# A change to a kernel

A Trainium2 kernel in raw Bass. Each change is traced through the code before it is run; then its result is given, and at the end why.

## The inputs

From the reference program:

~~~python
D_MODEL = 1024
BATCH = 1
SEQ = 512
DEPTH = 2
DA_HEADS = 4
DA_QK_DIM = 64
DA_V_DIM = 2 * DA_QK_DIM
DA_QK_WIDTH = DA_HEADS * 2 * DA_QK_DIM
DA_WIDTH = DA_HEADS * DA_V_DIM
ROPE_THETA = 500000.0
ROT_DIM = DA_QK_DIM // 4
Q_BLOCK = 128
HG_HEADS = 4
HG_K_DIM = 128
HG_V_DIM = 128
HG_K_WIDTH = HG_HEADS * HG_K_DIM
HG_V_WIDTH = HG_HEADS * HG_V_DIM
HG_CHUNK = 64
FFN_HIDDEN = -(-8 * D_MODEL // (3 * 256)) * 256
NORM_EPS = 1e-6
IN_SIZES = (DA_QK_WIDTH, DA_QK_WIDTH, DA_WIDTH,
            HG_K_WIDTH, HG_K_WIDTH, HG_K_WIDTH, HG_V_WIDTH, HG_V_WIDTH,
            D_MODEL, D_MODEL)
IN_WIDTH = sum(IN_SIZES)
DEPTH_2 = 1
N_Q_HEADS = 8
N_KV_HEADS = 2
HEAD_DIM = 64
Q_GROUP = N_Q_HEADS // N_KV_HEADS
ATTN_WIDTH = N_Q_HEADS * HEAD_DIM
KV_WIDTH = N_KV_HEADS * HEAD_DIM
WINDOW = 128
BLOCK = 128
N_BUCKETS = 32
MAX_DISTANCE = 128
NEG_INF = -1e30
SSM_WIDTH = D_MODEL // 2
SSM_GROUP = 16
SSM_GROUPS = SSM_WIDTH // SSM_GROUP
SSM_STATE = 64
DT_MIN = 1e-3
def setup_inputs(seed=0):
    out = dict(first_inputs(seed))
    for name, value in second_inputs(seed + 1).items():
        if name != "x":
            out[name + "_2"] = value
    return out
def setup_inputs(seed=0):
    import zlib
    import numpy as np
    out = dict(_drawn_inputs(seed))
    spreads = {}
    factors = {'da_norm': 3.727,
     'hg_norm': 6.02,
     'ffn_norm': 2.699,
     'sinks_2': 8.0,
     'lam_re_2': 64.0,
     'b_re_2': 3.062,
     'b_im_2': 3.071,
     'c_re_2': 3.086,
     'c_im_2': 3.091}
    for name, (base, spread) in spreads.items():
        noise = np.random.default_rng([zlib.crc32(name.encode()), seed]).standard_normal(out[name].shape)
        drawn = base * np.exp(spread * noise) if base else spread * noise
        out[name] = __import__('jax').numpy.asarray(drawn.astype(out[name].dtype))
    for name, factor in factors.items():
        out[name] = (out[name] * factor).astype(out[name].dtype)
    return out
~~~

## The kernel

This version passes the check below. Parts that the changes do not touch are left out, as marked.

~~~python
import math
from contextlib import ExitStack
import numpy as np
import concourse.bass as bass
from concourse import mybir
F32 = mybir.dt.float32
F32R = mybir.dt.float32r
I32 = mybir.dt.int32
U8 = mybir.dt.uint8
ALU = mybir.AluOpType
ACT = mybir.ActivationFunctionType
AX = mybir.AxisListType
ds = bass.ds
P = 128
D = 1024
S = 512
KD = D // P
TB = S // P
DEPTH = 2
HEADS = 4
BW = HEADS * P
FT = -(-8 * D // (3 * 256)) * 2
EPS = 1e-6
UC = 256
UNIT = KD * UC
C_AQ, C_AK, C_AV, C_BQ, C_BFF, C_BFB, C_BI, C_BG, C_GA, C_GB = (
    0, 512, 1024, 1536, 2048, 2560, 3072, 3584, 4096, 5120)
WIN_RUNS = [(C_BFF, 2), (C_BQ, 1), (C_BI, 1), (C_AQ, 3), (C_GA, 4), (C_BG, 1)]
U_BFF, U_BQ, U_BI, U_ATT, U_GATES, U_BG, U_WA, U_WB, U_WO, U_GU, U_DN, U_LAYER = (
    0, 2, 3, 4, 7, 11, 12, 13, 14, 16, 27, 33)
J_WA, J_WB, J_WO, J_GU, J_DN, J_LAYER = 12, 14, 16, 18, 29, 31
QH, KVH, HD = 8, 2, 64
D_FF = 4 * D
GROUPS, GC, NS = 32, 16, 64
PAIRS = GROUPS // 2
CT = 8
CH = S // CT
NEG = -1e30
U_SECOND = 27
C2_Q, C2_K, C2_V, C2_U, C2_GA, C2_GB = 0, 512, 640, 768, 1280, 2304
TWO_PI = 2 * math.pi
PI_HI = 6.28125
PI_MID = float(np.float32(np.floor((TWO_PI - PI_HI) * 2**21) / 2**21))
PI_LO = float(np.float32(TWO_PI - PI_HI - PI_MID))
GELU = 2 * math.sqrt(2 / math.pi)
ROUND = 1.5 * 2**23
PI_MAX = 3.1415925
R_ATTN, R_FFN, R_DA, R_HG, R_LB, R_FINAL, R_PRE2, R_POST2, R_MPRE2, R_ALL = (
    0, 16, 32, 40, 48, 64, 72, 80, 88, 96)
L_NEXT, L_FFN, L_DA, L_HG, L_LB, L_OMLB, L_NLAM, L_ALL = 0, 8, 16, 20, 24, 32, 40, 41
KB = 1024
class Signal:
    def __init__(self, sem, per_layer=0, credit=0):
        self.sem, self.per, self.credit = sem, per_layer, credit
    def at(self, layer, k):
        return layer * self.per + (k + self.credit)
def step(m, s, k):
    return m + (s + k) // 2, (s + k) % 2
def lam_init(layer):
    return 0.8 - 0.6 * math.exp(-0.3 * layer)
def t5_bucket(d, buckets=32, most=128):
    exact = buckets // 2
    if d < exact:
        return d
    f = np.float32(np.log(np.float32(d) / np.float32(exact))) / np.float32(math.log(most / exact))
    return min(exact + int(np.float32(f) * np.float32(buckets - exact)), buckets - 1)
def build_kernel(nc, io):
    with ExitStack() as ctx:
        build_in(nc, io, ctx)
def build_in(nc, io, ctx):
    def sb(name, shape, dt=F32):
        return ctx.enter_context(nc.sbuf_tensor(name, shape, dt))
    def sem(name, per_layer=0, credit=0):
        return Signal(ctx.enter_context(nc.semaphore(name)), per_layer, credit)
    xT = sb("xT", [P, KD, S])
    h_hi_at = nc.sbuf_base
    h_hi = sb("h_hi", [P, KD, S], F32R)
    h_lo_at = nc.sbuf_base
    h_lo = sb("h_lo", [P, KD, S], F32R)
    raw = sb("raw", [P, 2, UNIT])
    w_hi = sb("w_hi", [P, 2, UNIT], F32R)
    w_lo = sb("w_lo", [P, 2, UNIT], F32R)
    ARENA = 107 * KB
# ... lines 84 to 89 left out
    par = sb("par", [P, R_ALL])
# ... lines 91 to 106 left out
    st2 = sb("st2", [P, 6, 4])
    def at(name, kb, shape, dt=F32):
        n = 4 * int(np.prod(shape[1:])) if dt != U8 else int(np.prod(shape[1:]))
        assert kb * KB + n <= ARENA, name
        return nc.alloc_sbuf_tensor_at(name, shape, dt, offset=base + int(kb * KB))
    rms = at("rms", 104, [P, S])
    sq = at("sq", 88, [P, 6, S])
# ... lines 114 to 121 left out
    par_rows = at("par_rows", 16, [R_ALL, P])
# ... lines 123 to 128 left out
    QQ = at("QQ", 0, [P, 4, HEADS, S])
# ... lines 130 to 175 left out
    U = at("U", 60, [P, GROUPS, CH])
# ... lines 177 to 210 left out
    t5_dram = nc.dram_tensor("t5_dram", (QH, 3 * P), F32, kind="Internal").ap()
    psG = ctx.enter_context(nc.psum_tensor("psG", [P, 4, S], F32))
    psH = ctx.enter_context(nc.psum_tensor("psH", [P, 4, S], F32))
    DNORMS = 2
    NT = 2 * KD + HEADS
    raw_in = [sem("raw_in0"), sem("raw_in1")]
    hi_done = sem("hi_done")
    lo_done = sem("lo_done", credit=2)
# ... lines 219 to 221 left out
    ld_par, ld_misc = sem("ld_par"), sem("ld_misc")
    consts = sem("consts")
    setup = sem("setup")
    setup_pe = sem("setup_pe")
    setup_act = sem("setup_act")
    x_tr = sem("x_tr")
    x_cp = sem("x_cp")
# ... lines 229 to 238 left out
    n_hi = sem("n_hi", NT)
    n_lo = sem("n_lo", NT)
# ... lines 241 to 278 left out
    block = ctx.enter_context(nc.Block())
    def w_src(m, s, src, eng):
        eng.wait_ge(lo_done.sem, m * 2 + (s + 1))
        k, c = src.shape[1], src.shape[2]
        dst = raw[:, s, 0:k * c].rearrange("p (k c) -> p k c", k=k)
        for half in (slice(0, 64), slice(64, P)):
            eng.dma_start(dst[half], src[half]).then_inc(raw_in[s].sem, 16)
    def split_hi(act, m, s):
        act.wait_ge(raw_in[s].sem, m * 32 + 32)
        act.wait_ge(tick.sem, m * 4 + (2 * s + 2))
        act.copy(w_hi[:, s, :], raw[:, s, :]).then_inc(hi_done.sem, 1)
    def T(m, s, half):
        return m * 4 + (2 * s + 1 + half + tick.credit)
    def triple(pe, out, a_hi, a_lo, b_hi, b_lo, first, last):
        pe.matmul(out, a_hi, b_hi, start=first, stop=False)
        pe.matmul(out, a_hi, b_lo, start=False, stop=False)
        return pe.matmul(out, a_lo, b_hi, start=False, stop=last)
    def unit_ready(pe, m, s):
        pe.wait_ge(lo_done.sem, m * 2 + (s + 1 + lo_done.credit))
    def bank_ready(pe, jm, b):
        pe.wait_ge(psum_free[b].sem, jm + 1)
    def pe_feature(pe, m, s, jm, b, x_hi, x_lo, k_wait=None, tiles=(0, 1), by_tile=False):
        if 0 in tiles:
            unit_ready(pe, m, s)
            bank_ready(pe, jm, b)
        wh = w_hi[:, s, :].rearrange("p (k c) -> p k c", k=KD)
        wl = w_lo[:, s, :].rearrange("p (k c) -> p k c", k=KD)
        if by_tile:
            for k in range(KD):
                k_wait(k)
                for j in tiles:
                    c = slice(j * P, (j + 1) * P)
                    mm = triple(pe, psG[:, 2 * b + j, :], wh[:, k, c], wl[:, k, c], x_hi[:, k, :], x_lo[:, k, :],
                                k == 0, k == KD - 1)
                    if k == KD - 1:
                        mm.then_inc(tick.sem, 1)
            return
        for j in tiles:
            for k in range(KD):
                if k_wait is not None and j == 0:
                    k_wait(k)
                c = slice(j * P, (j + 1) * P)
                mm = triple(pe, psG[:, 2 * b + j, :], wh[:, k, c], wl[:, k, c], x_hi[:, k, :], x_lo[:, k, :],
                            k == 0, k == KD - 1)
            mm.then_inc(tick.sem, 1)
    def pe_token(pe, m, s, jm, halves=(0, 1)):
# ... lines 325 to 352 left out
    def slot(pair, buf):
        at_pair = 1 if pair == 3 and buf.shape[1] == 6 else pair
        return slice(2 * at_pair, 2 * at_pair + 2)
    def square_pair(act, layer, i, pair, src, buf):
        two = slice(2 * pair, 2 * pair + 2)
        if pair == 3 and buf.shape[1] == 6:
            act.wait_ge(d_early.sem, d_early.at(layer, i + 1))
        act.activation(buf[:, slot(pair, buf), :], src[:, two, :], ACT.Square).then_inc(d_sq.sem, 1)
    def fold(dve, layer, i, pair, buf):
        dve.wait_ge(d_sq.sem, d_sq.at(layer, 4 * i + pair + 1))
        mm = dve.tensor_tensor(buf[:, 0:2, :], buf[:, 0:2, :], buf[:, slot(pair, buf), :], ALU.add)
        if pair == 1:
            mm.then_inc(d_early.sem, 1)
        dve.drain()
        if pair == 3:
            dve.tensor_tensor(buf[:, 0, :], buf[:, 0, :], buf[:, 1, :], ALU.add).then_inc(d_fold.sem, 1)
    def weigh(dve, pair):
# ... lines 370 to 380 left out
        if pair == 3:
            mm.then_inc(d_fold.sem, 1)
    def sum_pe(pe, layer, i, buf, bank=0):
        pe.wait_ge(d_fold.sem, d_fold.at(layer, i + 1))
        pe.matmul(psH[:, bank, :], ones[:, 0:1].broadcast_to([P, P]), buf[:, 0, :], start=True, stop=True)\
          .then_inc(d_ss.sem, 1)
    def rms_act(act, layer, i):
        act.wait_ge(d_ss.sem, d_ss.at(layer, i + 1))
        act.activation(rms[:, :], psH[:, 0, :], ACT.Sqrt, scale=1.0 / D, bias=eps_ap).then_inc(d_sd.sem, 1)
    def inverse_rms(dve, layer, i):
        dve.wait_ge(d_sd.sem, d_sd.at(layer, i + 1))
        dve.reciprocal(rms[:, :], rms[:, :])
        dve.drain()
    def gained_hi(act, layer, t0, k, src, gain):
        act.activation(h_hi[:, k, :], src[:, k, :], ACT.Copy, scale=gain[:, k:k + 1]).then_inc(n_hi.sem, 1)
    def gained_lo(dve, layer, t0, k, src, gain):
        dve.wait_ge(n_hi.sem, n_hi.at(layer, t0 + k + 1))
        dve.scalar_tensor_tensor(out=h_lo[:, k, :], in0=src[:, k, :], scalar=gain[:, k:k + 1],
                                 in1=h_hi[:, k, :].bitcast(F32), op0=ALU.mult, op1=ALU.subtract)\
           .then_inc(n_lo.sem, 1)
    def columns_pe(pe, row, cut, at_col):
        for t in range(TB):
            mm = pe.matmul(psH[:, 1, at_col + 2 * t:at_col + 2 * t + 2], cut(row[0:1, :], t), ones[0:1, 0:2],
                           start=True, stop=True)
        return mm
    def in_order(row, t):
        return row[:, t * P:(t + 1) * P]
    def in_fours(row, t):
        return row.rearrange("p (m i) -> p i m", i=4)[:, t]
    def columns_copy(act, dst, at_col):
        return act.copy(dst[:, :], psH[:, 1, at_col:at_col + 2 * TB].rearrange("p (t two) -> p t two", two=2)[:, :, 0])
    def split_act(act, layer, tmp, hi, n):
        for k in range(n):
            act.wait_ge(n_tmp.sem, n_tmp.at(layer, k + 1))
            act.copy(hi(k), tmp[:, k, :]).then_inc(n_hi.sem, 1)
    def split_dve(dve, layer, t0, src, tmp, gain, scale, hi, lo, n):
        for k in range(n + 1):
            if k < n:
                dve.scalar_tensor_tensor(out=tmp[:, k, :], in0=src[:, k, :], scalar=gain[:, k:k + 1],
                                         in1=scale(k), op0=ALU.mult, op1=ALU.mult).then_inc(n_tmp.sem, 1)
            if k > 0:
                dve.wait_ge(n_hi.sem, n_hi.at(layer, t0 + k))
                dve.tensor_tensor(lo(k - 1), tmp[:, k - 1, :], hi(k - 1).bitcast(F32), ALU.subtract)\
                   .then_inc(n_lo.sem, 1)
    def heads_act(act, layer):
        act.activation(sq_a[:, :, :], oa[:, :, :], ACT.Square)
        act.activation(sq_b[:, :, :], ob[:, :, :], ACT.Square).then_inc(n_sq.sem, 1)
        act.wait_ge(n_ss.sem, n_ss.at(layer, 1))
        act.activation(hrm[0:2 * HEADS, :], psH[0:2 * HEADS, 0, :], ACT.Sqrt, scale=1.0 / P,
                       bias=eps_ap[0:2 * HEADS, :]).then_inc(n_sd.sem, 1)
    def heads_sum_pe(pe, layer):
        pe.wait_ge(n_sq.sem, n_sq.at(layer, 1))
        for n in range(2 * HEADS):
            mm = pe.matmul(psH[0:2 * HEADS, 0, :], one_hot[:, 2 * HEADS - n:4 * HEADS - n],
                           (sq_a, sq_b)[n // HEADS][:, n % HEADS, :], start=n == 0, stop=n == 2 * HEADS - 1)
        mm.then_inc(n_ss.sem, 1)
    def heads_inverse(dve, layer):
        dve.wait_ge(n_sd.sem, n_sd.at(layer, 1))
        dve.reciprocal(hrm[0:2 * HEADS, :], hrm[0:2 * HEADS, :])
        dve.drain()
        dve.tensor_copy(hr_parts[0:2 * HEADS, :], hrm[0:2 * HEADS, :])
        dve.drain()
        dve.tensor_tensor(hr_parts[32:32 + 2 * HEADS, :], hrm[0:2 * HEADS, :], hr_parts[0:2 * HEADS, :].bitcast(F32),
                          ALU.subtract).then_inc(n_rs.sem, 1)
    PARTS = 32 + 2 * HEADS
    def heads_spread_pe(pe, layer, b):
        if b == 0:
            pe.wait_ge(n_rs.sem, n_rs.at(layer, 1))
        else:
            pe.wait_ge(n_tmp.sem, n_tmp.at(layer, HEADS))
        for a in range(HEADS):
            n = b * HEADS + a
            mm = pe.matmul(psH[:, a, :], two_hot[0:PARTS, n:n + 1].broadcast_to([PARTS, P]), hr_parts[0:PARTS, :],
                           start=True, stop=True)
        mm.then_inc(n_rb.sem, 1)
    eps_ap = small[:, 48:49]
    T_ATTN, T_DA, T_FFN = 0, KD, KD + HEADS
    def halves(x, h):
        return x[:, :, :].rearrange("p a (n two i) -> p (a n) two i", two=2, i=h)
    def totals(level):
        n = HEADS * S >> level
        t = Tx if level % 2 == 0 else Ty
        return t[:, :, 0:n]
    ALL_PAIRS = DEPTH * U_LAYER + U_SECOND
# ... lines 465 to 488 left out
    def level_mix(act, layer, lv):
        if lv == 1:
            act.wait_ge(lev_mm.sem, lev_mm.at(layer, 1))
        else:
            act.wait_ge(lev_k.sem, lev_k.at(layer, lv - 1))
            act.wait_ge(lev_mm.sem, lev_mm.at(layer, lv))
        i = 1 << (lv - 1)
        act.copy(halves(k_mix, i)[:, :, 0, :], halves(Kf, i)[:, :, 0, :])
        act.copy(halves(k_mix, i)[:, :, 1, :], halves(Kb, i)[:, :, 1, :]).then_inc(mix_cp.sem, 1)
    def mixed_q(a, blk, i):
        both = QQ[:, 0, a, blk * P:(blk + 1) * P]
        return bass.AP(both.tensor, both.offset,
                       [[both.ap[0][0], P], [2 * i, P // (2 * i)], [2 * HEADS * S + i, 2], [1, i]])
# ... lines 502 to 515 left out
    def level_copy(dve, layer, lv):
        if lv:
            dve.memset(small[:, 63:64], 0.0)
        for a in range(HEADS):
            if lv == 0:
                mm = dve.tensor_copy(s_diag[:, a, :], psH[:, a, :])
            else:
                m = masks[:, lv - 1:lv, :].broadcast_to([P, TB, P])
                mm = dve.copy_predicated(s_diag[:, a, :].rearrange("p (b t) -> p b t", b=TB), m,
                                         psH[:, a, :].rearrange("p (b t) -> p b t", b=TB))
        mm.then_inc(lev_cp.sem, 1)
        dve.wait_ge(lev_cp.sem, lev_cp.at(layer, lv + 1))
    def blk(x, a, j):
        return x[:, a, j * P:(j + 1) * P]
    def mate_pe(pe, layer):
        pe.wait_ge(lev_up.sem, lev_up.at(layer, 9))
        pe.wait_ge(lev_cp.sem, lev_cp.at(layer, 8))
        for a in range(HEADS):
            for s in range(TB):
                k, q = (Kf, Qf) if s % 2 == 0 else (Kb, Qb)
                mm = pe.matmul(psH[:, a, s * P:(s + 1) * P], blk(k, a, s), blk(q, a, s ^ 1), start=True, stop=True)
        mm.then_inc(lev_mm.sem, 1)
# ... lines 538 to 583 left out
    def qk_pe(pe, layer):
        for n, x in enumerate((a_q, a_k)):
            pe.wait_ge(rope_d.sem, rope_d.at(layer, n + 1))
            for a in range(HEADS):
                i = n * HEADS + a
                if not n and a >= 2:
                    pe.wait_ge(av_cp.sem, av_cp.at(layer, a + 1))
                if n:
                    pe.wait_ge(qk_cp.sem, qk_cp.at(layer, i - 3))
                for t in range(TB):
                    mm = pe.transpose(psH[:, a, t * P:(t + 1) * P], x[:, t, a * P:(a + 1) * P], ident[:, :])
                mm.then_inc(qk_tr.sem, 1)
    def qk_act(act, layer):
        for i in range(2 * HEADS):
            act.wait_ge(qk_tr.sem, qk_tr.at(layer, i + 1))
            if i < HEADS:
                act.activation(qT[:, i, :], psH[:, i, :], ACT.Copy, scale=64 ** -0.5).then_inc(qk_cp.sem, 1)
            else:
                act.copy(kT[:, i - HEADS, :], psH[:, i - HEADS, :]).then_inc(qk_cp.sem, 1)
    STEPS = HEADS * TB
    def attention_pe(pe, layer):
        um, jm = layer * U_LAYER, layer * J_LAYER
# ... lines 606 to 695 left out
    def reduce_angle(dve, out, ang, k, cosine):
# ... lines 697 to 707 left out
            dve.tensor_scalar(out, out, math.pi / 2, None, ALU.add)
            dve.drain()
        return dve.tensor_scalar(out, out, PI_MAX, -PI_MAX, ALU.min, ALU.max)
    def setup_pool(pool):
        pool.sem_inc(lo_done.sem, lo_done.credit)
        pool.memset(ident[:, :], 0.0).then_inc(consts.sem, 1)
        pool.memset(ones[:, :], 1.0).then_inc(consts.sem, 1)
        pool.memset(small[:, 48:49], EPS).then_inc(consts.sem, 1)
        pool.iota(iota_s[:, :], [[0, P]], base=0, channel_multiplier=1).then_inc(consts.sem, 1)
        pool.iota(iota_t[:, :], [[1, P]], base=0, channel_multiplier=0).then_inc(consts.sem, 1)
        pool.wait_ge(consts.sem, 5)
        pool.affine_select(out=ident[:, :], in_=ident[:, :], compare_op=ALU.not_equal, fill=1.0, base=0,
                           pattern=[[-1, P]], channel_multiplier=1).then_inc(consts.sem, 1)
    def first_weights(s):
        return io["w_in"][0, :, C_BFF + UC * s:C_BFF + UC * (s + 1)].rearrange("(k p) c -> p k c", p=P)
    def setup_sync(sp):
        rows = [(R_ATTN, io["attn_norm"].rearrange("l (k p) -> (l k) p", p=P)),
                (R_FFN, io["ffn_norm"].rearrange("l (k p) -> (l k) p", p=P)),
                (R_DA, io["da_norm"].rearrange("l (k p) -> (l k) p", p=P)),
                (R_HG, io["hg_norm"].rearrange("l (k p) -> (l k) p", p=P)),
                (R_LB, io["hg_lb_logits"].rearrange("d l (k p) -> (d l k) p", p=P)),
                (R_FINAL, io["final_norm"].rearrange("(k p) -> k p", p=P)),
                (R_PRE2, io["norm_mix_pre_2"].rearrange("l (k p) -> (l k) p", p=P)),
                (R_POST2, io["norm_mix_post_2"].rearrange("l (k p) -> (l k) p", p=P)),
                (R_MPRE2, io["norm_mlp_pre_2"].rearrange("l (k p) -> (l k) p", p=P))]
        for r, src in rows:
            sp.dma_start(par_rows[r:r + src.shape[0], :], src).then_inc(ld_par.sem, 16)
        w_src(0, 0, first_weights(0), sp)
        for a in range(TB):
            sp.dma_start(x_tok[:, a, :], io["x"].rearrange("a (t p) d -> p (a t) d", p=P)[:, a, :])\
              .then_inc(ld_x[a].sem, 16)
        w_src(0, 1, first_weights(1), sp)
        sp.dma_start(lam_rows[:, :, :].rearrange("p a d -> p (a d)"),
                     io["da_lambda"].rearrange("l a d -> (l a d)").partition_broadcast(P))\
          .then_inc(ld_misc.sem, 16)
        with nc.allow_non_contiguous_dma(reason="512 positions, one word each"):
            sp.dma_start(pos_i[:, :], io["positions"].rearrange("a (t p) -> p (a t)", p=P)).then_inc(ld_misc.sem, 16)
    def x_bank(k):
        return (psG, psH)[k // TB][:, k % TB, :]
    def setup_pe_part(pe):
        pe.sem_inc(tick.sem, tick.credit)
        pe.wait_ge(consts.sem, 6)
        pe.wait_ge(ld_par.sem, 144)
        pe.transpose(psH[:, 3, 0:R_ALL], par_rows[:, :], ident[0:R_ALL, 0:R_ALL]).then_inc(setup_pe.sem, 1)
        for t in range(TB):
            pe.wait_ge(ld_x[t].sem, 16)
            for k in range(KD):
                if t == 0 and k == KD - 1:
                    pe.wait_ge(setup.sem, 1)
                mm = pe.transpose(x_bank(k)[:, t * P:(t + 1) * P], x_tok[:, t, k * P:(k + 1) * P], ident[:, :])
                if t == TB - 1:
                    mm.then_inc(x_tr.sem, 1)
    def setup_dve(dve):
        dve.sem_inc(psum_free[0].sem, 1)
        dve.sem_inc(f2_q.sem, f2_q.credit)
        dve.sem_inc(psum_free[1].sem, 1)
        dve.wait_ge(setup_pe.sem, 1)
        dve.tensor_copy(par[:, :], psH[:, 3, 0:R_ALL])
        dve.drain().then_inc(setup.sem, 1)
        dve.tensor_tensor(small[:, 0:KD], par[:, R_FINAL:R_FINAL + KD], par[:, R_FINAL:R_FINAL + KD], ALU.mult)
        for k in range(KD):
            dve.wait_ge(x_tr.sem, k + 1)
            dve.tensor_copy(xT[:, k, :], x_bank(k)).then_inc(x_cp.sem, 1)
            if k:
                gained_lo(dve, 0, T_ATTN, k - 1, xT, par[:, R_ATTN:R_ATTN + KD])
        gained_lo(dve, 0, T_ATTN, KD - 1, xT, par[:, R_ATTN:R_ATTN + KD])
        for p in range(1, 4):
            fold(dve, 0, 0, p, sq)
    def setup_scalars(dve):
        lg = par[:, R_LB:R_LB + 16].rearrange("p (d l a) -> p d l a", d=2, l=DEPTH)
        dve.tensor_tensor(lbw[:, 0], lg[:, :, 0, :], lg[:, :, 1, :], ALU.max)
        dve.drain()
        for l in range(DEPTH):
            mm = dve.tensor_tensor(lbw[:, 1 + l], lg[:, :, l, :], lbw[:, 0], ALU.subtract)
        mm.then_inc(setup.sem, 1)
        dve.wait_ge(ld_misc.sem, 32)
        lam = lam_rows[:, :, :].rearrange("p (a b) d -> p a b d", b=2)
        dve.tensor_tensor(lam[:, :, 0, :], lam[:, :, 0, :], lam[:, :, 1, :], ALU.mult)
        dve.tensor_copy(pos_f[:, :], pos_i[:, :])
        dve.drain()
        dve.tensor_reduce(small[:, 50:54], lam[:, :, 0, :], AX.X, ALU.add)
        for f in range(8):
            dve.tensor_scalar(ropew[:, 0, :, f], pos_f[:, :], inv_freq[f], None, ALU.mult)
        dve.drain()
        reduce_angle(dve, ropew[:, 1], ropew[:, 0], ropec[:, :, :], True)
        reduce_angle(dve, ropew[:, 2], ropew[:, 0], ropes[:, :, :], False)
        dve.drain().then_inc(setup.sem, 1)
        dve.wait_ge(setup_act.sem, 1)
        dve.tensor_tensor(lbw[:, 3], lbw[:, 1], lbw[:, 2], ALU.add)
        dve.drain()
        dve.reciprocal(lbw[:, 0], lbw[:, 3])
        dve.drain()
        for l in range(DEPTH):
            dve.tensor_tensor(lbw[:, 1 + l], lbw[:, 1 + l], lbw[:, 0], ALU.mult)
        dve.drain()
        dve.tensor_tensor(lbw[:, 3], lbw[:, 1], lbw[:, 2], ALU.add)
        dve.tensor_copy(lbw[:, 4], lbw[:, 1])
        dve.drain()
        for l in range(DEPTH):
            p0 = lay[:, l, :]
            dve.tensor_tensor(p0[:, L_LB:L_LB + 8].rearrange("p (d a) -> p d a", d=2), lbw[:, 4 - l], lbw[:, 1],
                              ALU.subtract)
            if l < DEPTH - 1:
                dve.tensor_copy(p0[:, L_NEXT:L_NEXT + 8], par[:, R_ATTN + 8 * l + 8:R_ATTN + 8 * l + 16])
            else:
                dve.tensor_tensor(p0[:, L_NEXT:L_NEXT + 8], par[:, R_FINAL:R_FINAL + 8], par[:, R_PRE2:R_PRE2 + 8],
                                  ALU.mult)
            dve.tensor_copy(p0[:, L_FFN:L_FFN + 8], par[:, R_FFN + 8 * l:R_FFN + 8 * l + 8])
            dve.tensor_scalar(p0[:, L_DA:L_DA + 4], par[:, R_DA + 4 * l:R_DA + 4 * l + 4], 1.0 - lam_init(l), None,
                              ALU.mult)
            dve.tensor_copy(p0[:, L_HG:L_HG + 4], par[:, R_HG + 4 * l:R_HG + 4 * l + 4])
            dve.scalar_tensor_tensor(out=p0[:, L_NLAM:L_NLAM + 1], in0=small[:, 55 + 2 * l:56 + 2 * l],
                                     scalar=-lam_init(l), in1=small[:, 54 + 2 * l:55 + 2 * l], op0=ALU.add,
                                     op1=ALU.subtract)
        dve.drain()
        for l in range(DEPTH):
            dve.tensor_scalar(lay[:, l, L_OMLB:L_OMLB + 8], lay[:, l, L_LB:L_LB + 8], -1.0, 1.0, ALU.mult, ALU.add)
    def setup_masks(dve):
        dve.wait_ge(consts.sem, 5)
        dve.tensor_tensor(xor[:, :], iota_s[:, :], iota_t[:, :], ALU.bitwise_xor)
        dve.drain()
        for j in range(7):
            dve.tensor_scalar(masks[:, j, :], xor[:, :], float(1 << j), None, ALU.is_ge)
        dve.wait_ge(consts.sem, 6)
        dve.tensor_tensor(two_hot[:, :], ident[:, 0:2 * HEADS], ident[:, 32:32 + 2 * HEADS], ALU.add)
        dve.memset(one_hot[:, :], 0.0)
        dve.drain()
        dve.memset(one_hot[:, 2 * HEADS:2 * HEADS + 1], 1.0)
    def setup_act_part(act):
        act.wait_ge(setup.sem, 2)
        act.activation(lbw[:, 1:3], lbw[:, 1:3], ACT.Exp)
        act.wait_ge(setup.sem, 3)
        act.activation(small[:, 54:58], small[:, 50:54], ACT.Exp)
        act.activation(ropec[:, :, :], ropew[:, 1], ACT.Sin)
        act.activation(ropes[:, :, :], ropew[:, 2], ACT.Sin)
        act.drain().then_inc(setup_act.sem, 1)
    def layer_sync(sp, l):
        def w(name, rows, cols):
            return io[name][ds(l, 1), rows, cols].rearrange("a (k p) c -> p (a k) c", p=P)
# ... lines 847 to 862 left out
            for s in range(2):
                w_src(m + i + U_WO, s, w("w_o", slice(0, D), ds(i * 512 + 256 * s, UC)), sp)
        with sp.Fori(0, FT // 2) as i:
            for s, name in enumerate(("w_gate", "w_up")):
                w_src(m + i + U_GU, s, w(name, slice(0, D), ds(i * UC, UC)), sp)
        for u in range(12):
            k0 = KD * (u % 3)
            rows = slice(k0 * P, min(k0 + KD, FT) * P)
            w_src(m + U_DN + u // 2, u % 2, w("w_down", rows, slice(UC * (u // 3), UC * (u // 3) + UC)), sp)
            tables_sync(sp, l, u)
    def layer_pe(pe, l):
        um, jm = l * U_LAYER, l * J_LAYER
        def first_tile(k):
            pe.wait_ge(n_lo.sem, n_lo.at(l, T_ATTN + k + 1))
        for u in range(6):
            if l == 0 and u < 2:
                pe.wait_ge(x_cp.sem, 2 * u + 2)
            pe_feature(pe, um + u // 2, u % 2, jm + u // 2, u % 2, h_hi, h_lo, first_tile if u == 0 else None,
                       by_tile=u == 0)
            if u == 0:
                sum_pe(pe, l, 0, sq)
            if u == 3:
                pe.wait_ge(r_ok.sem, r_ok.at(l, 1))
                columns_pe(pe, rms, in_order, 0).then_inc(r_mm.sem, 1)
        for lv in range(8):
            level_pe(pe, l, lv)
            u = 6 + lv
            pe_token(pe, um + u // 2, u % 2, jm + u // 2, (0, 1) if lv < 7 else (0,))
        mate_pe(pe, l)
        pe_token(pe, um + u // 2, u % 2, jm + u // 2, (1,))
        for a in range(HEADS + 1):
            if a < HEADS:
                far_pe(pe, l, a)
            if a:
                hgrn_out_pe(pe, l, a - 1)
# ... lines 898 to 904 left out
        heads_spread_pe(pe, l, 1)
        pe.wait_ge(n_lo.sem, n_lo.at(l, T_DA + HEADS))
        pe_branch(pe, um + U_WA, 0, jm + J_WA, o_hi, o_lo, 0)
        pe_branch(pe, um + U_WA, 1, jm + (J_WA + 1), o_hi, o_lo, 0)
# ... lines 909 to 912 left out
        def merged_tile(k):
            pe.wait_ge(m_lod.sem, m_lod.at(l, k + 1))
# ... lines 915 to 917 left out
        def ffn_tile(k):
            pe.wait_ge(n_lo.sem, n_lo.at(l, T_FFN + k + 1))
        pe_feature(pe, um + U_GU, 0, jm + J_GU, 0, h_hi, h_lo, ffn_tile)
        sum_pe(pe, l, 1, sq)
# ... lines 922 to 925 left out
        for p in range(4):
            bank_ready(pe, jm + (J_DN + p // 2), p % 2)
            for v in range(3):
                u = 3 * p + v
                def hidden_tile(k, v=v):
                    pe.wait_ge(f_lod.sem, f_lod.at(l, KD * v + k + 1))
                pe_part(pe, um + (U_DN + u // 2), u % 2, p % 2, hid_hi, hid_lo, KD * v,
                        min(KD, FT - KD * v), v == 0, v == 2, hidden_tile if p == 0 else None)
                tables_pe(pe, l, u)
    def pe_part(pe, m, s, b, x_hi, x_lo, k0, nk, first, last, k_wait=None):
        unit_ready(pe, m, s)
        wh = w_hi[:, s, 0:nk * UC].rearrange("p (k c) -> p k c", k=nk)
        wl = w_lo[:, s, 0:nk * UC].rearrange("p (k c) -> p k c", k=nk)
        for j in range(2):
            for k in range(nk):
                if k_wait is not None and j == 0:
                    k_wait(k)
                c = slice(j * P, (j + 1) * P)
                mm = triple(pe, psG[:, 2 * b + j, :], wh[:, k, c], wl[:, k, c], x_hi[:, k0 + k, :],
                            x_lo[:, k0 + k, :], first and k == 0, last and k == nk - 1)
            mm.then_inc(tick.sem, 1)
    def layer_act(act, l):
        um = l * U_LAYER
# ... lines 949 to 1001 left out
        def output_gate(u):
            m, s = um + U_BG, u
            split_hi(act, m + 1, s)
            act.wait_ge(bg_z.sem, bg_z.at(l, 2 * u + 2))
            act.activation(sg[:, 2 * u:2 * u + 2, :], sg[:, 2 * u:2 * u + 2, :], ACT.Sigmoid).then_inc(g_sig.sem, 1)
# ... lines 1007 to 1010 left out
        for a in range(HEADS):
            act.wait_ge(g_mul.sem, g_mul.at(l, a + 1))
            act.copy(o_hi[:, HEADS + a, :], ob[:, a, :]).then_inc(g_hi.sem, 1)
        for u in range(4):
            if u < 2:
                split_hi(act, um + (U_WA + 1 + u // 2), u % 2)
                continue
            for k in range(4 * (u - 2), 4 * (u - 2) + 4):
                act.wait_ge(m_sum.sem, m_sum.at(l, k + 1))
                act.copy(m_hi[:, k, :], ga[:, k, :]).then_inc(m_hid.sem, 1)
            split_hi(act, um + (U_WA + 1 + u // 2), u % 2)
        for p in range(4):
# ... lines 1023 to 1056 left out
    def layer_dve(dve, l):
        um = l * U_LAYER
# ... lines 1059 to 1113 left out
        def output_gate(a):
            m, s, j = um + U_BG, a // 2, a % 2
            dve.wait_ge(tick.sem, T(m, s, j))
            mm = dve.tensor_tensor(sg[:, a, :], psG[:, a, :], rms[:, :], ALU.mult).then_inc(bg_z.sem, 1)
            if j:
                dve.drain().then_inc(psum_free[s].sem, 1)
# ... lines 1120 to 1137 left out
        for a in range(HEADS):
            dve.wait_ge(g_hi.sem, g_hi.at(l, a + 1))
            dve.tensor_tensor(o_lo[:, HEADS + a, :], ob[:, a, :], o_hi[:, HEADS + a, :].bitcast(F32),
                              ALU.subtract).then_inc(g_lo.sem, 1)
        dve.wait_ge(g_sig.sem, g_sig.at(l, 4))
        for u in range(2):
# ... lines 1144 to 1163 left out
        for p in range(4):
# ... lines 1165 to 1167 left out
            for j in range(2):
                k = 2 * p + j
                dve.wait_ge(tick.sem, T(um + (U_WO + p // 2), s, j))
                dve.tensor_tensor(xT[:, k, :], xT[:, k, :], psG[:, 2 * s + j, :], ALU.add).then_inc(x_done.sem, 1)
                if j:
                    dve.drain().then_inc(psum_free[s].sem, 1)
# ... lines 1174 to 1176 left out
        with dve.Fori(0, FT // 2) as i:
# ... lines 1178 to 1191 left out
            for j in range(2):
                dve.wait_ge(f_hid.sem, f_hid.at(l, 0) + i * 2 + (j + 1))
                dve.tensor_tensor(hid_lo[:, ds(i * 2 + j, 1), :].rearrange("p a t -> p (a t)"), ht[:, j, :],
                                  hid_hi[:, ds(i * 2 + j, 1), :].bitcast(F32).rearrange("p a t -> p (a t)"),
                                  ALU.subtract).then_inc(f_lod.sem, 1)
        dve.drain()
        dve.tensor_tensor(rms[:, :], rms[:, :], rms[:, :], ALU.mult)
        dve.drain()
        for p in range(4):
# ... lines 1201 to 1207 left out
            for j in range(2):
# ... lines 1209 to 1213 left out
                dve.drain()
                dve.tensor_tensor(xT[:, k, :], xT[:, k, :], xtmp[:, 0, :], ALU.add).then_inc(x_done.sem, 1)
                dve.drain()
                if p == 3:
# ... lines 1218 to 1224 left out
    TW = 2 * PAIRS * (CT + 1 + CT + 2 * GC)
    bias_d = nc.dram_tensor("bias_d", (P, QH * 2 * P), F32, kind="Internal").ap()
    tab_d = nc.dram_tensor("tab_d", (P, TW), F32, kind="Internal").ap()
    win_d = nc.dram_tensor("win_d", (P, 2, PAIRS, P), F32, kind="Internal").ap()
    wt_d = nc.dram_tensor("wt_d", (P, 2, PAIRS, CT * GC), F32, kind="Internal").ap()
    kern_d = nc.dram_tensor("kern_d", (GC, GROUPS, 2 * P), F32, kind="Internal").ap()
    rot_d = nc.dram_tensor("rot_d", (P, 2 * PAIRS * CH), F32, kind="Internal").ap()
    def hat(name, kb, shape, dt=F32):
        assert kb * KB + 4 * int(np.prod(shape[1:])) <= 32 * KB, name
        return nc.alloc_sbuf_tensor_at(name, shape, dt, offset=h_hi_at + int(kb * KB))
# ... lines 1235 to 1251 left out
    HP = PAIRS // 2
# ... lines 1253 to 1268 left out
    ROW_TR, FLIP_MM, C_TR, WIN_TR, K_MM = 1, 2, 3, 4, 6
    DT_OK, MAG_OK, BIAS_OK, WIN_OK = 1, 2, 3, 4
# ... lines 1271 to 1333 left out
    def tables_stored(act, l):
        if l == 0:
            act.wait_ge(st_bias.sem, 16)
            act.wait_ge(st_tab.sem, 16)
            act.wait_ge(st_win.sem, 32)
        else:
            act.wait_ge(st_wt.sem, 64)
            act.wait_ge(st_kern.sem, 80)
            act.wait_ge(st_rot.sem, 16)
# ... lines 1343 to 1404 left out
    def tables_dve(dve, l, p):
        if l == 0 and p == 0:
            small_tables(dve)
        if l == 0 and p == 1:
            input_tables(dve)
        if l == 1 and p == 0:
            output_tables(dve)
        if l == 1 and p == 1:
            kernel_tables(dve)
            rotations(dve)
    def small_tables(d):
        a = s5
        DT, LR, LI, MAG, CO, SI, AR, AI, FR, FI, A, B, C = range(13)
        def tt(o, x, y, op):
            return d.tensor_tensor(o, x, y, op)
# ... lines 1420 to 1568 left out
    def rotations(dve):
        tt, a = dve.tensor_tensor, s5
        CO, SI = 4, 5
# ... lines 1572 to 1594 left out
    UB, JB = DEPTH * U_LAYER, DEPTH * J_LAYER
    V_U, V_Q, V_KV, V_GLU, V_WS, V_WA, V_WO, V_FA, V_DA, V_FB, V_DB = 0, 2, 4, 9, 14, 16, 18, 22, 30, 38, 46
    V_G = (5, 6, 7, 8, 10, 11, 12, 13)
    K_U, K_Q, K_KV, K_GLU, K_WS, K_WA, K_WO, K_FA, K_DA, K_FB, K_DB = 0, 2, 4, 9, 15, 19, 23, 27, 35, 39, 47
    K_G = (5, 6, 7, 8, 11, 12, 13, 14)
    STEPS2 = (("gate", 3), ("glu", 0), ("gate", 4), ("gate", 5), ("gate", 6), ("gate", 7), ("ssm", 0), ("ssm", 1))
    def un(k):
        return step(UB, 0, k)
    def jn(k):
        return step(JB, 0, k)
    def Tn(k, half):
        return T(*un(k), half)
    def split_next(act, k):
        if k + 2 < 2 * U_SECOND:
            split_hi(act, *un(k + 2))
# ... lines 1610 to 1626 left out
    Y_SS, Y_SP = 1, 2
    Y_SD, Y_DG = 1, 2
# ... lines 1629 to 1636 left out
        def w_gate(g):
            w_src(*un(V_G[g]), w2[:, :, C2_GA + UC * g:C2_GA + UC * (g + 1)], sp)
# ... lines 1639 to 1698 left out
    def second_pool(pool):
        pool.memset(exch[:, :], 0.0).then_inc(consts.sem, 1)
        pool.wait_ge(consts.sem, 7)
        pool.affine_select(out=exch[:, :], in_=exch[:, :], compare_op=ALU.not_equal, fill=1.0, base=-(P - 1),
                           pattern=[[1, P]], channel_multiplier=1).then_inc(consts.sem, 1)
    r_h2 = rms
    def scales_dve(dve):
        dve.wait_ge(d_sd.sem, d_sd.at(DEPTH, 1))
        dve.reciprocal(r_x1[:, :], rms[:, :])
        dve.wait_ge(d_ss.sem, d_ss.at(DEPTH, 2))
        dve.drain()
        dve.tensor_tensor(rms[:, :], r_x1[:, :], psH[:, 1, :], ALU.mult)
        dve.drain()
        dve.tensor_tensor(rms[:, :], rms[:, :], r_x1[:, :], ALU.mult)
        dve.drain().then_inc(r2_sq.sem, 1)
        inverse_rms(dve, DEPTH, 1)
        dve.tensor_tensor(r_h2[:, :], r_x1[:, :], rms[:, :], ALU.mult)
        dve.drain().then_inc(r2_ok.sem, 1)
    def half_pe(pe, kind, n, tiles):
        if kind == "gate":
            pe_feature(pe, *un(V_G[n]), *jn(K_G[n]), h_hi, h_lo, tiles=tiles)
        elif kind == "glu":
            pe_branch2(pe, V_GLU, K_GLU, z_hi, z_lo, lambda k: pe.wait_ge(z_lod.sem, k + 1),
                       tuple(2 * h + j for h in tiles for j in range(2)))
        else:
            pe_branch2(pe, V_WS + n, K_WS + 2 * n, zz_hi, zz_lo, lambda k: pe.wait_ge(zz_lod.sem, k + 1),
                       tuple(2 * h + j for h in tiles for j in range(2)))
# ... lines 1726 to 1769 left out
        jm, b = jn(K_KV)
# ... lines 1771 to 1785 left out
        def y_bank(n, i):
            return psH[CH * n:CH * n + CH, 2 * (i % 2) + i // 8, i // 2 % 4 * P:(i // 2 % 4 + 1) * P]
# ... lines 1788 to 1857 left out
        def merged_tile(k):
            pe.wait_ge(m2_lod.sem, k + 1)
        for k in range(4):
            pe_feature(pe, *un(V_WO + k), *jn(K_WO + k), m2_hi, m2_lo, merged_tile if k == 0 else None)
        def column_sums(tile, first, last):
            for c in range(TB):
                mm = pe.matmul(psH[:, c, 0:2], sq_y2[:, tile, c * P:(c + 1) * P], ones[:, 0:2],
                               start=first, stop=last)
            return mm
# ... lines 1867 to 1875 left out
        def mlp_tile(k):
            pe.wait_ge(n_lo.sem, n_lo.at(DEPTH, KD + k + 1))
# ... lines 1878 to 1961 left out
    def bank2(j, t):
        return 2 * jn(j + t // 2)[1] + t % 2
    def gate_tile(t):
        return (g2a, g2b)[t // KD][:, t % KD, :]
    def gate_sigmoid(act, t):
        act.wait_ge(g2_z.sem, t + 1)
        act.activation(gate_tile(t), gate_tile(t), ACT.Sigmoid).then_inc(g2_sig.sem, 1)
    def gate_scaled(dve, t):
        n, j = t // 2, t % 2
        b = jn(K_G[n])[1]
        dve.wait_ge(tick.sem, Tn(V_G[n], j))
        dve.tensor_tensor(gate_tile(t), psG[:, 2 * b + j, :], r_h2[:, :], ALU.mult).then_inc(g2_z.sem, 1)
        if j:
            dve.drain().then_inc(psum_free[b].sem, 1)
    def attention_out(act, n):
        act.wait_ge(l_av.sem, n + 1)
        rows = slice(HD * (n % 2), HD * (n % 2) + HD)
        act.copy(q2[rows, :, (n // 2) * P:(n // 2 + 1) * P],
                 psH[rows, 2, :].rearrange("p (j q) -> p j q", j=4)).then_inc(l_ov.sem, 1)
    def glu_sigmoid(act, h):
        act.wait_ge(tick.sem, Tn(V_GLU, h))
        for t in (2 * h, 2 * h + 1):
            mm = act.activation(z_w[:, 0, t, :], psG[:, bank2(K_GLU, t), :], ACT.Sigmoid)
        mm.then_inc(psum_free[jn(K_GLU + h)[1]].sem, 1)
        act.drain().then_inc(glu_sg.sem, 1)
    def second_act(act):
# ... lines 1988 to 2042 left out
        for n in range(8):
# ... lines 2044 to 2054 left out
            if n == 3:
                for f in range(4):
                    act.wait_ge(zz_ok.sem, f + 1)
                    act.copy(zz_hi[:, f, :], z2[:, f, :]).then_inc(zz_hid.sem, 1)
            if kind == "gate":
                gate_sigmoid(act, 2 * i_unit)
# ... lines 2061 to 2065 left out
            w = 2 if n // 2 else 1
            act.copy(pT[:, 0:w, :], psH[:, 2:2 + w, :]).then_inc(l_pt.sem, 1)
        attention_out(act, 7)
        act.drain()
        for f in range(4):
            act.copy(o2_hi[:, f, :], q2[:, f, :]).then_inc(o2_hid.sem, 1)
        split_next(act, V_WS + 1)
        for k in range(2):
            for t in range(4 * k, 4 * k + 4):
                act.wait_ge(m2_sum.sem, t + 1)
                act.copy(m2_hi[:, t, :], g2a[:, t, :]).then_inc(m2_hid.sem, 1)
            split_next(act, V_WA + k)
        for k in range(4):
# ... lines 2079 to 2091 left out
        act.activation(y_col[:, 0, :], psH[:, :, 0], ACT.Sqrt,
                       scale=1.0 / D, bias=eps_ap).then_inc(y_act.sem, 1)
        act.wait_ge(y_dve.sem, Y_RS)
        for c in range(TB):
# ... lines 2096 to 2102 left out
        for half, vf, kf in ((0, V_FA, K_FA), (1, V_FB, K_FB)):
            with act.Fori(0, 4) as i:
                for s in range(2):
# ... lines 2106 to 2108 left out
                    for j in range(2):
                        t = 2 * s + j
                        act.wait_ge(f2_q.sem, i * 4 + (16 * half + t - 1 + f2_q.credit))
                        act.wait_ge(tick.sem, T(m, s, j))
                        mm = act.activation(r2[:, j, :], psG[:, 2 * b + j, :], ACT.Relu).then_inc(f2_r.sem, 1)
                    act.drain().then_inc(psum_free[b].sem, 1)
                    for j in range(2):
                        t = 2 * s + j
                        act.wait_ge(f2_q.sem, i * 4 + (16 * half + t + 1 + f2_q.credit))
                        act.copy(hid2_hi[:, ds(i * 4 + t, 1), :].rearrange("p a t -> p (a t)"), hq2[:, j, :])\
                           .then_inc(f2_hid.sem, 1)
# ... lines 2120 to 2142 left out
    def down_first(act, c):
        act.wait_ge(y_dve.sem, Y_R3)
        for t in range(TB):
            b = jn(K_DA + 2 * c + t // 2)[1]
            act.wait_ge(tick.sem, Tn(V_DA + 4 * c + 3, t // 2))
            mm = act.activation(y2t[:, t, S * c:S * c + S], psG[:, 2 * b + t % 2, :], ACT.Copy, scale=r3c[:, t:t + 1])
            if t % 2:
                mm.then_inc(psum_free[b].sem, 1)
        act.drain().then_inc(y_x2.sem, 1)
    def lg_w(n):
        return lg[:, :, 0:(2 * P if n // 2 else P)]
# ... lines 2154 to 2184 left out
    def second_dve(dve):
# ... lines 2186 to 2232 left out
        def gated(gate, u, k, v, pairs=(0, 1)):
            for j in range(2 * pairs[0], 2 * pairs[-1] + 2):
                t = 4 * u + j
                dve.wait_ge(tick.sem, Tn(v, j // 2))
                mm = tt(gate[:, t, :], gate[:, t, :], psG[:, bank2(k, j), :], ALU.mult)
                if j % 2:
                    mm.then_inc(psum_free[jn(k + j // 2)[1]].sem, 1)
        def gated_ssm(u, h):
            dve.wait_ge(g2_sig.sem, KD + 4 * u + 2 * h + 2)
            gated(g2b, u, K_WS + 2 * u, V_WS + u, (h,))
        for n in range(8):
# ... lines 2244 to 2284 left out
            if n == 3:
                for f in range(4):
                    dve.wait_ge(zz_hid.sem, f + 1)
                    tt(zz_lo[:, f, :], z2[:, f, :], zz_hi[:, f, :].bitcast(F32), ALU.subtract).then_inc(zz_lod.sem, 1)
        for f in range(4):
            dve.wait_ge(o2_hid.sem, f + 1)
            tt(o2_lo[:, f, :], q2[:, f, :], o2_hi[:, f, :].bitcast(F32), ALU.subtract).then_inc(o2_lod.sem, 1)
        gated_ssm(1, 1)
        for u in range(2):
# ... lines 2294 to 2308 left out
        m, s = un(V_FA)
        dve.wait_ge(lo_done.sem, m * 2 + (s + 1 + lo_done.credit))
        m, s = un(V_FA + 1)
        dve.wait_ge(raw_in[s].sem, m * 32 + 32)
        dve.wait_ge(tick.sem, Tn(V_WO + 3, 1))
        dve.tensor_copy(w_hi[:, s, :], raw[:, s, :]).then_inc(hi_done.sem, 1)
        dve.wait_ge(y_act.sem, Y_SD)
        dve.reciprocal(y_col[:, 1, :], y_col[:, 0, :]).then_inc(y_dve.sem, 1)
        dve.wait_ge(y_ok.sem, 4)
        dve.wait_ge(y_pe.sem, Y_SP)
        for k in range(KD + 1):
            if k < KD:
                tt(psH[:, 1 + k % 2, :], y2[:, k, :], psH[:, 0, :], ALU.mult)
                dve.drain()
                tt(xT[:, k, :], xT[:, k, :], psH[:, 1 + k % 2, :], ALU.add).then_inc(x2_ok.sem, 1)
            if k:
                gained_lo(dve, DEPTH, KD, k - 1, xT, par[:, R_MPRE2:R_MPRE2 + KD])
        for p in range(1, 4):
            fold(dve, DEPTH, 1, p, sq_x2)
        for half, vf, kf, vd, kd in ((0, V_FA, K_FA, V_DA, K_DA), (1, V_FB, K_FB, V_DB, K_DB)):
            with dve.Fori(0, 4) as i:
                for s in range(2):
# ... lines 2331 to 2335 left out
                    for j in range(2):
                        t = 2 * s + j
                        dve.wait_ge(f2_hid.sem, i * 4 + (16 * half + t + 1))
                        tt(hid2_lo[:, ds(i * 4 + t, 1), :].rearrange("p a t -> p (a t)"), hq2[:, j, :],
                           hid2_hi[:, ds(i * 4 + t, 1), :].bitcast(F32).rearrange("p a t -> p (a t)"),
                           ALU.subtract).then_inc(f2_lod.sem, 1)
            if half == 0:
                dve.wait_ge(d_ss.sem, d_ss.at(DEPTH, 3))
# ... lines 2344 to 2368 left out
    def down_second(dve, c, t):
        b = jn(K_DB + 2 * c + t // 2)[1]
        if c and t % 2 == 0:
            dve.wait_ge(x2_tr.sem, TB + t // 2 + 1)
        else:
            dve.wait_ge(tick.sem, Tn(V_DB + 4 * c + 3, t // 2))
        dve.scalar_tensor_tensor(out=y2t[:, t, S * c:S * c + S], in0=psG[:, 2 * b + t % 2, :], scalar=r3c[:, t:t + 1],
                                 in1=y2t[:, t, S * c:S * c + S], op0=ALU.mult, op1=ALU.add).then_inc(y_ok.sem, 1)
        if t % 2:
            dve.drain().then_inc(psum_free[b].sem, 1)
    @block.sync
    def _(sp):
        setup_sync(sp)
        for l in range(DEPTH):
            layer_sync(sp, l)
        second_sync(sp)
    @block.gpsimd
    def _(pool):
        setup_pool(pool)
        second_pool(pool)
        with pool.Fori(0, ALL_PAIRS) as m:
            for s in range(2):
                pool.wait_ge(hi_done.sem, m * 2 + (s + 1))
                pool.tensor_tensor(w_lo[:, s, :], raw[:, s, :], w_hi[:, s, :].bitcast(F32), ALU.subtract)\
                    .then_inc(lo_done.sem, 1)
        pool.wait_ge(ld_gain.sem, 16)
        for t in range(TB):
            pool.wait_ge(y_ok.sem, 8 + t + 1)
            pool.tensor_tensor(yg[:, t, S:D], y2t[:, t, S:D], gain_row[:, S:D], ALU.mult).then_inc(yg_ok.sem, 1)
    @block.scalar
    def _(act):
        split_hi(act, 0, 0)
        for p in range(4):
            for k in (2 * p, 2 * p + 1):
                act.wait_ge(x_cp.sem, k + 1)
                gained_hi(act, 0, T_ATTN, k, xT, par[:, R_ATTN:R_ATTN + KD])
            if p == 1:
                split_hi(act, 0, 1)
        for p in range(4):
            square_pair(act, 0, 0, p, xT, sq)
        for l in range(DEPTH):
            layer_act(act, l)
        second_act(act)
    @block.vector
    def _(dve):
        setup_dve(dve)
        for l in range(DEPTH):
            layer_dve(dve, l)
        second_dve(dve)
    @block.tensor
    def _(pe):
        setup_pe_part(pe)
        for l in range(DEPTH):
            layer_pe(pe, l)
        second_pe(pe)
_INS = ["x", "positions", "w_in", "da_lambda", "da_norm", "hg_lb_logits", "hg_norm", "w_a", "w_b", "w_o", "attn_norm",
# ... lines 2425 to 2428 left out
def kernel(**inputs):
# ... lines 2430 to 2435 left out
    for name in _INS:
        a = _np.ascontiguousarray(inputs[name])
        arrays[f"in_{name}_dram"] = a
        io[name] = nc.dram_tensor(f"in_{name}_dram", a.shape, _mybir.dt.from_np(a.dtype), kind="ExternalInput").ap()
    io["out"] = nc.dram_tensor("out_0_dram", (1, S, D), F32, kind="ExternalOutput").ap()
# ... lines 2441 to 2444 left out
~~~

## The check

Each version is built for the chip and then run in the instruction-level simulator with its race detector on. The run must end, and the outputs must be finite and agree with the reference within bounds. A version can fail by a data race, a semaphore race, a deadlock, NaN or inf, wrong values, a read of memory that it has not written, or a refusal by the build. The simulator fills memory that was never written with NaN and refuses most reads of bytes that still belong to an earlier tile.

## Change 1, to the kernel above

~~~diff
--- before.py
+++ after.py
@@ -394,8 +394,10 @@
     def gained_hi(act, layer, t0, k, src, gain):
         act.activation(h_hi[:, k, :], src[:, k, :], ACT.Copy, scale=gain[:, k:k + 1]).then_inc(n_hi.sem, 1)
     def gained_lo(dve, layer, t0, k, src, gain):
+        gained_lo_of(dve, layer, t0, k, src[:, k, :], gain)
+    def gained_lo_of(dve, layer, t0, k, tile, gain):
         dve.wait_ge(n_hi.sem, n_hi.at(layer, t0 + k + 1))
-        dve.scalar_tensor_tensor(out=h_lo[:, k, :], in0=src[:, k, :], scalar=gain[:, k:k + 1],
+        dve.scalar_tensor_tensor(out=h_lo[:, k, :], in0=tile, scalar=gain[:, k:k + 1],
                                  in1=h_hi[:, k, :].bitcast(F32), op0=ALU.mult, op1=ALU.subtract)\
            .then_inc(n_lo.sem, 1)
     def columns_pe(pe, row, cut, at_col):
@@ -720,7 +722,8 @@
                            pattern=[[-1, P]], channel_multiplier=1).then_inc(consts.sem, 1)
     def first_weights(s):
         return io["w_in"][0, :, C_BFF + UC * s:C_BFF + UC * (s + 1)].rearrange("(k p) c -> p k c", p=P)
-    def setup_sync(sp):
+    def setup_loads_act(act):
+        w_src(0, 0, first_weights(0), act)
         rows = [(R_ATTN, io["attn_norm"].rearrange("l (k p) -> (l k) p", p=P)),
                 (R_FFN, io["ffn_norm"].rearrange("l (k p) -> (l k) p", p=P)),
                 (R_DA, io["da_norm"].rearrange("l (k p) -> (l k) p", p=P)),
@@ -731,8 +734,8 @@
                 (R_POST2, io["norm_mix_post_2"].rearrange("l (k p) -> (l k) p", p=P)),
                 (R_MPRE2, io["norm_mlp_pre_2"].rearrange("l (k p) -> (l k) p", p=P))]
         for r, src in rows:
-            sp.dma_start(par_rows[r:r + src.shape[0], :], src).then_inc(ld_par.sem, 16)
-        w_src(0, 0, first_weights(0), sp)
+            act.dma_start(par_rows[r:r + src.shape[0], :], src).then_inc(ld_par.sem, 16)
+    def setup_sync(sp):
         for a in range(TB):
             sp.dma_start(x_tok[:, a, :], io["x"].rearrange("a (t p) d -> p (a t) d", p=P)[:, a, :])\
               .then_inc(ld_x[a].sem, 16)
@@ -765,12 +768,16 @@
         dve.tensor_copy(par[:, :], psH[:, 3, 0:R_ALL])
         dve.drain().then_inc(setup.sem, 1)
         dve.tensor_tensor(small[:, 0:KD], par[:, R_FINAL:R_FINAL + KD], par[:, R_FINAL:R_FINAL + KD], ALU.mult)
+        dve.wait_ge(hi_done.sem, 1)
+        dve.tensor_tensor(w_lo[:, 0, :], raw[:, 0, :], w_hi[:, 0, :].bitcast(F32), ALU.subtract).then_inc(lo_done.sem, 1)
+        dve.wait_ge(x_tr.sem, 1)
+        dve.tensor_copy(xT[:, 0, :], x_bank(0)).then_inc(x_cp.sem, 1)
         for k in range(KD):
-            dve.wait_ge(x_tr.sem, k + 1)
+            gained_lo_of(dve, 0, T_ATTN, k, xT[:, k, :] if k < 2 else x_bank(k), par[:, R_ATTN:R_ATTN + KD])
+        dve.wait_ge(hi_done.sem, 2)
+        dve.tensor_tensor(w_lo[:, 1, :], raw[:, 1, :], w_hi[:, 1, :].bitcast(F32), ALU.subtract).then_inc(lo_done.sem, 1)
+        for k in range(2, KD - 3):
             dve.tensor_copy(xT[:, k, :], x_bank(k)).then_inc(x_cp.sem, 1)
-            if k:
-                gained_lo(dve, 0, T_ATTN, k - 1, xT, par[:, R_ATTN:R_ATTN + KD])
-        gained_lo(dve, 0, T_ATTN, KD - 1, xT, par[:, R_ATTN:R_ATTN + KD])
         for p in range(1, 4):
             fold(dve, 0, 0, p, sq)
     def setup_scalars(dve):
@@ -875,11 +882,15 @@
         def first_tile(k):
             pe.wait_ge(n_lo.sem, n_lo.at(l, T_ATTN + k + 1))
         for u in range(6):
-            if l == 0 and u < 2:
-                pe.wait_ge(x_cp.sem, 2 * u + 2)
-            pe_feature(pe, um + u // 2, u % 2, jm + u // 2, u % 2, h_hi, h_lo, first_tile if u == 0 else None,
-                       by_tile=u == 0)
-            if u == 0:
+            if l == 0 and u == 1:
+                pe.wait_ge(x_cp.sem, KD - 4)
+                pe_feature(pe, um, 1, jm, 1, h_hi, h_lo, tiles=(0,))
+                sum_pe(pe, l, 0, sq)
+                pe_feature(pe, um, 1, jm, 1, h_hi, h_lo, tiles=(1,))
+            else:
+                pe_feature(pe, um + u // 2, u % 2, jm + u // 2, u % 2, h_hi, h_lo, first_tile if u == 0 else None,
+                           by_tile=u == 0)
+            if l > 0 and u == 0:
                 sum_pe(pe, l, 0, sq)
             if u == 3:
                 pe.wait_ge(r_ok.sem, r_ok.at(l, 1))
@@ -2386,7 +2397,8 @@
     def _(pool):
         setup_pool(pool)
         second_pool(pool)
-        with pool.Fori(0, ALL_PAIRS) as m:
+        pool.wait_ge(lo_done.sem, 2 + lo_done.credit)
+        with pool.Fori(1, ALL_PAIRS) as m:
             for s in range(2):
                 pool.wait_ge(hi_done.sem, m * 2 + (s + 1))
                 pool.tensor_tensor(w_lo[:, s, :], raw[:, s, :], w_hi[:, s, :].bitcast(F32), ALU.subtract)\
@@ -2397,13 +2409,23 @@
             pool.tensor_tensor(yg[:, t, S:D], y2t[:, t, S:D], gain_row[:, S:D], ALU.mult).then_inc(yg_ok.sem, 1)
     @block.scalar
     def _(act):
+        setup_loads_act(act)
         split_hi(act, 0, 0)
-        for p in range(4):
-            for k in (2 * p, 2 * p + 1):
-                act.wait_ge(x_cp.sem, k + 1)
-                gained_hi(act, 0, T_ATTN, k, xT, par[:, R_ATTN:R_ATTN + KD])
-            if p == 1:
+        act.wait_ge(setup.sem, 1)
+        act.wait_ge(x_tr.sem, 2)
+        act.copy(xT[:, 1, :], x_bank(1))
+        act.wait_ge(x_cp.sem, 1)
+        for k in range(KD):
+            act.wait_ge(x_tr.sem, k + 1)
+            act.activation(h_hi[:, k, :], xT[:, k, :] if k < 2 else x_bank(k), ACT.Copy,
+                           scale=par[:, R_ATTN + k:R_ATTN + k + 1]).then_inc(n_hi.sem, 1)
+            if k == 4:
                 split_hi(act, 0, 1)
+        for k in range(KD - 3, KD):
+            act.wait_ge(n_lo.sem, n_lo.at(0, T_ATTN + k + 1))
+            act.copy(xT[:, k, :], x_bank(k))
+        act.wait_ge(x_cp.sem, KD - 4)
+        act.drain()
         for p in range(4):
             square_pair(act, 0, 0, p, xT, sq)
         for l in range(DEPTH):
~~~

### Trace

1. Hunks in order.
 - `gained_lo` now delegates to `gained_lo_of`, which takes the tile as `in0`. It touches `h_lo`, `h_hi`, `n_hi`, `n_lo`.
 - `setup_loads_act`: the nine `par_rows` loads and `w_src(0, 0, ...)` move from sync to the ACT queue (`ld_par`, `raw_in[0]`, `lo_done`).
 - `setup_dve`: DVE makes `w_lo` for units (0,0) and (0,1), copies `xT` tile 0, runs `gained_lo_of` for k=0..7 with PSUM operands from k=2, then copies tiles 2..4.
 - `layer_pe`: in layer 0, `u == 1` is split by tile with `sum_pe` between the halves; the `x_cp` wait becomes `KD - 4`.
 - Pool: waits `lo_done` at 2 + credit, and the loop starts at 1.
 - ACT: copies `xT` tile 1, makes eight `h_hi` tiles, copies tiles 5..7, drains, then squares.

2. `lo_done` values. Pool does `sem_inc(lo_done.sem, lo_done.credit)`, giving 2. ACT's `w_src(0, 0)` waits for 1 and sync's `w_src(0, 1)` for 2; both are met by the credit. DVE raises it to 3, then 4. `unit_ready` for (0,0) asks 0+1+2=3 and for (0,1) asks 4. Sync's (1,0) load asks 3, so `raw` half 0 is refilled only after DVE's subtraction. Can Pool's and DVE's increments mix? Pool's first loop increment follows `pool.wait_ge(lo_done.sem, 2 + lo_done.credit)`, which is 4, and at m=1, s=0 it waits `hi_done` 3. The streams are ordered.

3. `x_cp` total. DVE increments for tile 0 and for `range(2, KD - 3)`, that is k=2,3,4: four in all. The waits are 1 and `KD - 4` = 4. All printed waits can be met.

4. Cycle test. PE: `consts`, `ld_par` 144 = 9*16 from ACT, the transpose, then the x transposes; bank psH 3 waits `setup` 1. DVE: par copy, `setup` 1, then `hi_done` 1, which needs ACT's `split_hi(act, 0, 0)`, fed by `raw_in[0]` 32. ACT then needs `setup` 1, `x_tr` 2 and `x_cp` 1, the last after DVE's w_lo. After k=4 ACT does `split_hi(act, 0, 1)`, which asks `tick` 0*4+4. Does that need the first matmuls? Before the change the same call stood after only four `gained_hi`, before unit 0 could end, so the credit must supply 4; it is no new block. DVE at k=5 waits for `n_hi` 6, after that split. ACT's last copies wait `n_lo` 6..8, which DVE gives before its `hi_done` 2 wait, already satisfiable. No cycle appears.

5. PSUM banks. Tiles 0..3 are psG 0..3; tiles 4..7 are psH 0..3. For k>=2 ACT reads bank k, and DVE reads it only after `n_hi` k+1. DVE recopies banks 2..4 after `n_hi` 8. ACT recopies 5..7 after `n_lo` k+1. Those sets are disjoint, so ACT and DVE do not meet in one bank; the Trainium skill's PSUM page makes even two concurrent reads of one bank and quadrant a collision.

6. PE reuse of those banks. Unit 0 writes psG 0 and 1 after `n_lo` 1. That follows DVE's copy of bank 0 and, through `n_hi` 1, the earlier ACT read of bank 1. Unit 1 writes psG 2 and 3 after `x_cp` 4, behind DVE's copies of 2..4. `sum_pe` writes psH 0, tile 4's bank: also covered. psH 1 is next written by `columns_pe` behind `r_ok`; its producer in `layer_dve` is left out, so nothing is claimed there.

7. Split unit 1. `tiles=(0,)` does `unit_ready` and `bank_ready`; `tiles=(1,)` skips both, and the same unit and bank pair are already held. Two `tick` increments still occur. `sum_pe` needs `d_fold` 1, from folds after squares; neither needs tile 1 of unit 1. It closes.

8. Operands. `scalar_tensor_tensor` with `in0` in PSUM and `in1` in SBUF has one PSUM tensor, which VectorE permits. ACT reads PSUM legally. `w_lo` as an fp32r output of a subtraction matches Pool's own form. `par` is read by ACT after `act.wait_ge(setup.sem, 1)`, posted by DVE's drain.

9. `xT` tile 0, written by DVE and read by DVE in `gained_lo_of` k=0. Between stands `wait_ge(n_hi 1)`, whose increment comes from ACT behind `act.wait_ge(x_cp.sem, 1)`, the completion of that very copy. Same-engine read-after-write is ordered through a round trip.

10. `xT` tile 1, written by ACT: `act.copy(xT[:, 1, :], x_bank(1))`, with no increment. The reader is ACT's own `act.activation(h_hi[:, 1, :], xT[:, 1, :], ...)`. What stands between? `x_cp` 1 comes from DVE's copy of tile 0, which never waits on ACT's copy (only on `hi_done` 1, before it). Activation k=0 follows and reads tile 0. Then `wait_ge(x_tr 2)`, already met, comes from PE transposes. There is no drain and no wait on a semaphore raised at or after the copy's completion.

11. Is ACT queue order enough? The skill's PSUM page gives ScalarE a strict FIFO queue, but that is issue order. Its VectorE page reports a same-engine read-after-write stale without a semaphore, and says the vendor's compiler treats such an edge as needing one. It also says one intervening DVE op removed the fault; for ACT, with activation k=0 between, the skill does not say. The kernel's practice agrees with an explicit edge: `attention_out(act, 7)` is followed by `act.drain()` before ACT copies `q2`, and the new code itself drains before the squares. The detector needs an ordering edge, and none of the printed lines supplies one for tile 1.

12. The remaining readers of `xT`. DVE's k=1 read waits `n_hi` 2, behind ACT's copy. Squares: tiles 0 and 2..4 come by `x_cp` 4; tiles 1 and 5..7 by `act.drain()`. These close; only the k=1 activation precedes any drain.

13. Weighing. Semaphore totals, bank reuse and the absence of a cycle hold on the printed lines. The one open access is ACT's activation of `xT` tile 1 on its own undrained copy. The values would probably come out right given the instruction between, so a report from the race detector is the likelier form of failure. The forecast is a data race on `xT[:, 1, :]`; the doubt is whether the detector accepts ACT program order with an instruction between.

Verdict before the run: it fails with a data race (chance of passing: 36 in 100).

### Result

The version failed with a data race.

~~~text
RaceCondition: Single-core race (core 0)
READ(xT) without proper synchronization with prior op WRITE(xT) which is Activation instruction #13, but this READ is only synchronized with Activation instructions through #12.
Prior Instruction I-1036 : ACT TensorCopy wait:S[x_tr]>=2 out=[dt.float32@xT_set+512:[[4096, 128], [1, 512]]] in=[dt.float32@psG_set+512:[[2048, 128], [1, 512]]] 
Current Instruction I-1041 : ACT Activation wait:S[x_tr]>=2 out=[dt.float32r@h_hi_set+512:[[4096, 128], [1, 512]]] in=[dt.float32@xT_set+512:[[4096, 128], [1, 512]], 0, dt.float32@par_set+1:[[96, 128], [1, 1]], 0] func=ActivationFunctionType.Copy  update:S[n_hi]++1
~~~

## Trying a fix

Steps 10 and 11 found this fault. I-1036 is the undrained `act.copy(xT[:, 1, :], x_bank(1))`, Activation instruction #13; I-1041 is the k=1 activation reading the same 512 elements, ordered only through #12. A drain must follow the copy; no other printed copy shares the slip.

~~~diff
--- before.py
+++ after.py
@@ -2415,4 +2415,5 @@
         act.wait_ge(x_tr.sem, 2)
         act.copy(xT[:, 1, :], x_bank(1))
+        act.drain()
         act.wait_ge(x_cp.sem, 1)
         for k in range(KD):
~~~

The drain orders the completed copy before every later ACT instruction, so the k=1 read is covered, and `n_hi` 1 also follows the copy's read of psG bank 1 before PE reuses it. No semaphore count or space changes, and the copy's waits do not depend on later ACT work, so no cycle is added. The remaining risk is a second race behind left-out lines, such as an arena alias or a later reader of `xT`. Chance of passing: 84 in 100.

The patched version passed the check.

The run confirms that the drain closes the race on tile 1 and that no second fault shows; the patched version was not run on a chip. The patch cures the fault and keeps the change. "A drain must follow the copy" is too strong: an increment on the copy, waited for before k=1, would also serve. A drain after `act.wait_ge(x_cp.sem, 1)` is another place.

## Why change 1 failed

The deciding rule comes from the checker's message and the Trainium skill's VectorE page: on ScalarE and VectorE, queue order does not make a same-engine read after write safe.

In the passing kernel DVE made every `xT` copy, and ACT waited for `x_cp` at k+1.

Whether a chip would be harmed is unclear: the page measured stale reads for adjacent ops and says that one intervening DVE op removed them; here activation k=0 on ACT stands between. This was not run on a chip.

The trace in hindsight. The forecast was right, and by the true cause. Steps 10 and 11 decided it, and both hold.

The result settles the doubt in step 13: the checker does not accept ACT program order with an instruction between. Step 4 inferred the `tick` credit of 4 from the old position of the split, since its definition is left out; step 6 left the producer of `r_ok` open for the same reason. The trace named no second fault, and the patched version passed with only the drain added.

To carry over. When a copy moves onto the engine that later reads its result, look for a drain, or a wait on a semaphore raised at or after that copy's completion; a wait met by another engine's earlier work does not order it.
